# A change to a kernel

A Trainium2 kernel in raw Bass. Each change is traced through the code before it is run; then its result is given, and at the end why.

## The inputs

From the reference program:

~~~python
D_MODEL = 1024
BATCH = 1
SEQ = 256
DEPTH = 1
DEC_BATCH = 1
DEC_SEQ = 1024
PAST_LEN = 512
GRID_W = 64
HEAD_DIM = 128
N_HEADS = D_MODEL // HEAD_DIM
N_KV_HEADS = N_HEADS // 4
Q_BLOCK = 128
ROPE_THETA = 10000.0
ATTN_W = N_HEADS * HEAD_DIM
KV_W = N_KV_HEADS * HEAD_DIM
POOL_WINDOWS = (2, 4, 8, 16)
POOL_GROUPS = len(POOL_WINDOWS)
POOL_W = D_MODEL // 2
POOL_GC = POOL_W // POOL_GROUPS
IN_W = ATTN_W + 2 * KV_W + POOL_W + 2 * D_MODEL
N_EXP_GROUPS = 4
EXP_PER_GROUP = 4
N_EXPERTS = N_EXP_GROUPS * EXP_PER_GROUP
TOP_K = 2
D_EXPERT = 256
EPS = 1e-6
kernel_name = "hybrid_diffusion_prefix_gqa_pool_hiermoe_step"
_drawn_inputs = setup_inputs
def setup_inputs(seed: int = 0) -> dict:
    key = jax.random.key(seed)
    ks = jax.random.split(key, 26)
    f32 = jnp.float32
    nrm = lambda k, shape, s: jax.random.normal(k, shape, f32) * s
    return {
        'x_prompt': nrm(ks[0], (BATCH, SEQ, D_MODEL), 1.0),
        'x_sample': nrm(ks[1], (DEC_BATCH, DEC_SEQ, D_MODEL), 1.0),
        'cache_k': nrm(ks[2], (DEC_BATCH, DEPTH, PAST_LEN, N_KV_HEADS, HEAD_DIM), 1.0),
        'cache_v': nrm(ks[3], (DEC_BATCH, DEPTH, PAST_LEN, N_KV_HEADS, HEAD_DIM), 1.0),
        'c': nrm(ks[4], (DEC_BATCH, D_MODEL), 1.0),
        'c_ctx': nrm(ks[5], (D_MODEL,), 1.0),
        'norm1_g': 1.0 + nrm(ks[6], (DEPTH, D_MODEL), 0.02),
        'norm2_g': 1.0 + nrm(ks[7], (DEPTH, D_MODEL), 0.02),
        'w_ada': nrm(ks[8], (DEPTH, D_MODEL, 6 * D_MODEL), 0.5 * D_MODEL ** -0.5),
        'b_ada': nrm(ks[9], (DEPTH, 6 * D_MODEL), 0.02),
        'w_in': nrm(ks[10], (DEPTH, D_MODEL, IN_W), D_MODEL ** -0.5),
        'q_norm_g': 1.0 + nrm(ks[11], (DEPTH, HEAD_DIM), 0.02),
        'k_norm_g': 1.0 + nrm(ks[12], (DEPTH, HEAD_DIM), 0.02),
        'w_pool': nrm(ks[13], (DEPTH, POOL_GROUPS, POOL_GC, POOL_GC), POOL_GC ** -0.5),
        'pool_scale': 1.0 + nrm(ks[14], (DEPTH, POOL_W), 0.02),
        'w_branch_a': nrm(ks[15], (DEPTH, ATTN_W, D_MODEL), ATTN_W ** -0.5),
        'w_branch_b': nrm(ks[16], (DEPTH, POOL_W, D_MODEL), POOL_W ** -0.5),
        'w_out': nrm(ks[17], (DEPTH, D_MODEL, D_MODEL), D_MODEL ** -0.5),
        'w_router_group': nrm(ks[18], (DEPTH, D_MODEL, N_EXP_GROUPS), D_MODEL ** -0.5),
        'w_router_expert': nrm(ks[19], (DEPTH, D_MODEL, N_EXPERTS), D_MODEL ** -0.5),
        'w_exp_gate': nrm(ks[20], (DEPTH, N_EXPERTS, D_MODEL, D_EXPERT), D_MODEL ** -0.5),
        'w_exp_up': nrm(ks[21], (DEPTH, N_EXPERTS, D_MODEL, D_EXPERT), D_MODEL ** -0.5),
        'w_exp_down': nrm(ks[22], (DEPTH, N_EXPERTS, D_EXPERT, D_MODEL), D_EXPERT ** -0.5),
        'final_norm_g': 1.0 + nrm(ks[23], (D_MODEL,), 0.02),
    }
def setup_inputs(seed=0):
    import zlib
    import numpy as np
    out = dict(_drawn_inputs(seed))
    spreads = {}
    factors = {'cache_k': 8.0,
     'cache_v': 8.0,
     'norm1_g': 2.887,
     'norm2_g': 5.567,
     'q_norm_g': 8.0,
     'k_norm_g': 3.092,
     'pool_scale': 8.0,
     'final_norm_g': 2.902}
    for name, (base, spread) in spreads.items():
        noise = np.random.default_rng([zlib.crc32(name.encode()), seed]).standard_normal(out[name].shape)
        drawn = base * np.exp(spread * noise) if base else spread * noise
        out[name] = __import__('jax').numpy.asarray(drawn.astype(out[name].dtype))
    for name, factor in factors.items():
        out[name] = (out[name] * factor).astype(out[name].dtype)
    return out
~~~

## The kernel

This version passes the check below. Parts that the changes do not touch are left out, as marked.

~~~python
from collections import namedtuple
from contextlib import ExitStack
import numpy as np
import concourse.bass as bass
from concourse import mybir
ALU = mybir.AluOpType
ACT = mybir.ActivationFunctionType
AX = mybir.AxisListType
F32 = mybir.dt.float32
F32R = mybir.dt.float32r
I32 = mybir.dt.int32
P = 128
D = 1024
CTX, LAT, PAST = 256, 1024, 512
TOK = CTX + LAT
TILES = TOK // P
CTX_TILES = CTX // P
KC = D // P
HEADS, KV, HD = 8, 2, 128
GRP = HEADS // KV
KEYS = TOK + PAST
KEY_TILES = KEYS // P
# ... lines 23 to 33 left out
XPW = 4 * PADW + TOK
# ... lines 35 to 41 left out
class Tally:
    def __init__(self, eng, sem):
        self.eng, self.sem, self.n, self.extra = eng, sem, 0, 0
    def step(self, ins):
        ins.then_inc(self.sem, 1)
        self.n += 1
        self.eng.wait_ge(self.sem, self.extra + self.n)
# ... lines 49 to 53 left out
def build(nc, io, last_block=99):
    with ExitStack() as ctx:
        base = (nc.sbuf_base + 31) // 32 * 32
        def at(name, shape, dt, off):
            return nc.alloc_sbuf_tensor_at(name, shape, dt, offset=base + off)
# ... lines 59 to 63 left out
        KB = 1024
        RA, RHL, RKV, RW, RS, RC = 0, 40 * KB, 120 * KB, 176 * KB, 200 * KB, 205 * KB
        psum = ctx.enter_context(nc.psum_tensor("psum", [P, 4096], F32))
# ... lines 67 to 71 left out
        ident = small("ident", [P, P])
        ones = small("ones", [P, P])
# ... lines 74 to 76 left out
        mods = small("mods", [P, 48, 2])
# ... lines 78 to 87 left out
        esum = small("esum", [P, 2, GRP])
        gate1 = small("gate1", [P, 4])
        einv = small("einv", [P, 2, GRP])
# ... lines 91 to 111 left out
        dpool = at("dpool", [P, 4, TOK], F32, RKV)
        qT = at("qT", [P, HEADS, TOK], F32, RA)
        cos = at("cos", [P, LAT], F32, RKV + 28 * KB)
        sin = at("sin", [P, LAT], F32, RKV + 32 * KB)
        rtmp = at("rtmp", [P, LAT], F32, RKV + 36 * KB)
        sq = [at(f"sq{j}", [P, TOK], F32, RKV + (40 + 5 * j) * KB) for j in range(2)]
# ... lines 118 to 124 stand in the diff
        s = {}
        for n in ("eps_r x_ss rs_used consts rope wpool_in icnt_in x_sq x_scaled xT_ps xT_outa xT_outd c_in c_sig c_silu fa_mm fa_rows fa_turn fa_mods ada_mm0 ada_mm1 ada_rows0 ada_rows1 ada_turn mods_r0 mods_r1 ada_in0 ada_in1 "
                  "mods_b h_raw h_hi_r h_lo_r w_in0 w_hi0 w_hi1 w_lo0 w_lo1 mm0 mm1 ps_free0 ps_free1 pad0 xp_in xp_used "
                  "d_done gate_r0 gate_r1 gate_st0 gate_st1 py_ps py_out py_st sq_r0 sq_r1 ss_mm rt_sq rt_r rs_mm rs_out q_raw q_sin q_cos q_fin "
                  "k_fin k_hi k_lo kout v_raw vout v_ps v_out_a v_out_d cache_in cache_hi cache_lo dve_c").split():
# ... lines 130 to 135 left out
        def pass_wait(pool):
            pool.sem_inc(passed, 1)
        par_sets = (0, 1536)
        AUX = (3072, 3584)
        ROWS_AT = AUX[0]
        FIRST = (0, 4, 1, 5, 2, 6, 3, 7)
# ... lines 142 to 148 stand in the diff
            def _(sp):
                sp.dma_start(cc[:], io["cvec"]).then_inc(s["c_in"], 16)
                for t in range(TILES):
                    sp.dma_start(xt[:, t, :], io["x"][t]).then_inc(x_in[t], 16)
                    if t == 0:
                        sp.dma_start(ident[:], io["ident"]).then_inc(s["consts"], 16)
# ... lines 155 to 162 left out
                def load_w(n):
                    sp.wait_ge(s["w_lo1"], n)
                    sp.dma_start(w_raw[:], io["w_in"][bass.ds(n, 1)].rearrange("o p k n -> p (o k) n")).then_inc(s["w_in0"], 16)
                def load_ada(n, j):
# ... lines 167 to 170 left out
                    sp.dma_start(ada[j][:], io["w_ada"][bass.ds(2 * n + j, 1)].rearrange("o p k n -> p (o k) n")).then_inc(s[f"ada_in{j}"], 16)
# ... lines 172 to 176 left out
                for c in range(4):
                    if c:
                        sp.wait_ge(s["xp_used"], c)
                    sp.dma_start(icnt[:], io["icnt"][c:c + 1, :].broadcast_to([P, TOK])).then_inc(s["icnt_in"], 16)
                    if c == 1:
                        load_w(2)
                def store_gate(i, j):
                    sp.wait_ge(s[f"gate_r{j}"], i + 1)
                    sp.dma_start(io["gates"][bass.ds(2 * i + j, 1)].rearrange("o p n -> p (o n)"), gst[j][:]).then_inc(s[f"gate_st{j}"], 16)
# ... lines 186 to 206 left out
                    sp.wait_ge(s["q_raw"], HEADS + j + 1)
                    sp.dma_start(io["out_k"][j], kraw[j][:, 0:CTX]).then_inc(s["kout"], 16)
                for j in range(2):
# ... lines 210 to 217 stand in the diff
                for j in range(2):
                    sp.wait_ge(s[f"gate_st{j}"], 16 * GATE_PAIRS)
                sp.wait_ge(s["cache_in"], 32)
            @block.tensor
            def _(pe):
# ... lines 223 to 330 left out
                def spread(n, j):
                    pe.wait_ge(s["rt_r"], 2 * n + j + 1)
                    pe.wait_ge(s["rs_out"], 2 * (2 * n + j))
                    for t in range(TILES):
                        a = par_sets[j] + TOK + t * P if t < CTX_TILES else AUX[0] + (t - CTX_TILES) * P
                        mm = pe.transpose(psum[:, a:a + P], rt[:, t:t + 1].broadcast_to([P, P]), ident[:])
                    mm.then_inc(s["rs_mm"], 1)
# ... lines 338 to 345 left out
                for j in range(2):
                    pe.wait_ge(s["v_raw"], j + 1)
                    for q, (g, w) in enumerate(GROUPS):
                        n = 3 * j + q
# ... lines 350 to 356 stand in the diff
                        mm.then_inc(s["v_ps"], 1)
            @block.scalar
            def _(act):
                def act_out(t):
                    act.wait_ge(s["xT_ps"], t + 1)
                    nc.scalar.copy(xnT[:, 0:4, t * P:(t + 1) * P],
# ... lines 363 to 380 left out
                def split(n, j):
                    act.wait_ge(s["w_in0"], 16 * (n + 1))
                    act.wait_ge(s[f"mm{j}"], n)
                    nc.scalar.copy(w_hi[j][:], w_raw[:, :, j * P:(j + 1) * P]).then_inc(s[f"w_hi{j}"], 1)
                split(0, 0)
                split(0, 1)
                for k in range(KC):
                    act.wait_ge(s["h_raw"], k + 1)
                    nc.scalar.copy(h_hi[:, k, :], xnT[:, k, :]).then_inc(s["h_hi_r"], 1)
                for n in range(XP_PAIRS):
                    for j in range(2):
# ... lines 392 to 400 left out
                        act.sem_inc(s[f"ps_free{j}"], 1)
                with act.Fori(0, GATE_PAIRS) as i:
                    for j in range(2):
# ... lines 404 to 407 left out
                        act.sem_inc(s[f"ps_free{j}"], 1)
# ... lines 409 to 424 left out
                def root(n, j):
                    act.wait_ge(s["ss_mm"], 2 * n + j + 1)
                    act.wait_ge(s["rs_mm"], 2 * n + j)
                    nc.scalar.activation(rt[:], psum[:, par_sets[j] + TOK:par_sets[j] + TOK + TILES], ACT.Sqrt,
                                         bias=eps[:], scale=1.0 / HD).then_inc(s["rt_sq"], 1)
                    act.wait_ge(s["rs_mm"], 2 * n + j + 1)
                    act.wait_ge(s["rs_used"], 2 * n + j)
                    nc.scalar.copy(rsb[:, 0:CTX], psum[:, par_sets[j] + TOK:par_sets[j] + TOK + CTX]).then_inc(s["rs_out"], 1)
                    nc.scalar.copy(rsb[:, CTX:TOK], psum[:, AUX[0]:AUX[0] + LAT]).then_inc(s["rs_out"], 1)
# ... lines 434 to 443 left out
                for j in range(2):
                    act.wait_ge(s["k_fin"], j + 1)
                    nc.scalar.copy(kT_hi[:, j, 0:TOK], kraw[j][:]).then_inc(s["k_hi"], 1)
                act.wait_ge(s["k_lo"], 2)
                act.wait_ge(s["kout"], 32)
                for j in range(2):
                    act.wait_ge(s[f"mm{j}"], V0 + 1)
                    if j == 1:
                        act.wait_ge(s["mm1"], V0 + 1)
# ... lines 453 to 463 stand in the diff
                    pool.wait_ge(s[f"w_hi{j}"], n + 1)
                    nc.gpsimd.tensor_tensor(w_lo[j][:], w_raw[:, :, j * P:(j + 1) * P], w_hi[j][:], ALU.subtract).then_inc(s[f"w_lo{j}"], 1)
                split(0, 0)
                split(0, 1)
                for n in range(1, G0 + 1):
                    split(n, 0)
# ... lines 470 to 483 left out
                for j in range(2):
                    pool.wait_ge(s["k_hi"], j + 1)
                    nc.gpsimd.tensor_tensor(kT_lo[:, j, 0:TOK], kraw[j][:], kT_hi[:, j, 0:TOK], ALU.subtract).then_inc(s["k_lo"], 1)
                pool.wait_ge(s["cache_hi"], 1)
                nc.gpsimd.tensor_tensor(kT_lo[:, :, TOK:KEYS], kc_raw[:], kT_hi[:, :, TOK:KEYS], ALU.subtract).then_inc(s["cache_lo"], 1)
            @block.vector
            def _(dve):
# ... lines 491 to 498 left out
                dve.sem_inc(s["eps_r"], 1)
# ... lines 500 to 506 left out
                dve.sem_inc(s["c_silu"], 1)
# ... lines 508 to 522 left out
                def first_mods(i):
# ... lines 524 to 526 left out
                    dve.sem_inc(s["fa_mods"], 1)
# ... lines 528 to 538 left out
                def low(k):
                    dve.wait_ge(s["h_hi_r"], k + 1)
                    nc.vector.tensor_tensor(h_lo[:, k, :], xnT[:, k, :], h_hi[:, k, :], ALU.subtract).then_inc(s["h_lo_r"], 1)
# ... lines 542 to 572 left out
                def loop_mods(n, j):
                    dve.wait_ge(s["ada_turn"], 2 * (n - 4) + j + 1)
                    own.step(turned_mods(bass.ds(4 * n + 2 * j, 2)))
                    dve.sem_inc(s[f"mods_r{j}"], 1)
# ... lines 577 to 582 left out
                dve.sem_inc(s["ada_rows1"], 1)
                dve.sem_inc(s["mods_r1"], 1)
                for c in range(4):
# ... lines 586 to 588 left out
                    lo, hi = 1, XPW
                    own.step(nc.vector.tensor_tensor(win[0][:, 1:XPW], src[:, 0:XPW - 1], src[:, 1:XPW], ALU.add))
                    src, sh = win[0], 1
                    for d in range(c):
                        dst = win[(d + 1) % 2]
                        lo, hi = lo + sh, hi - sh
# ... lines 595 to 602 left out
                    dve.sem_inc(s["xp_used"], 1)
# ... lines 604 to 606 left out
                    dve.sem_inc(s["d_done"], 1)
# ... lines 608 to 614 left out
                dve.sem_inc(s["mods_b"], 1)
                def norm_rope(n, j, dst_all, dst_parts):
# ... lines 617 to 620 left out
                    dve.sem_inc(s["rt_r"], 1)
# ... lines 622 to 625 left out
                    dve.sem_inc(s[f"ps_free{j}"], 1)
                    dve.sem_inc(s["rs_used"], 1)
                    dve.sem_inc(s["q_raw"], 1)
# ... lines 629 to 631 left out
                    dve.sem_inc(s["q_sin"], 1)
# ... lines 633 to 638 left out
                with dve.Fori(0, Q_PAIRS) as i:
                    own.enter(i, 24)
                    for j in range(2):
                        h = bass.ds(2 * i + j, 1)
                        norm_rope(i, j, qT[:, h, :].rearrange("p o n -> p (o n)"),
                                  lambda a, b: qT[a:b, h, CTX:TOK].rearrange("p o n -> p (o n)"))
                        dve.sem_inc(s["q_fin"], 1)
                    own.leave(Q_PAIRS)
# ... lines 647 to 670 stand in the diff
                  "mg_hi mg_lo_d mg_lo_p wo_in wo_hi0 wo_hi1 wo_lo0 wo_lo1 mmO0 mmO1 ost_r0 ost_r1 o_turn o_add "
                  "x_in dve_c act_c").split():
            s["m_" + n] = sem("b3_" + n)
# ... lines 674 to 688 stand in the diff
            return Unit(u, kv, (qt + CTX_TILES) * P, None, LAT_KEYS, CTX)
        units = [latent(u, u // 8)._replace(par=u % 2) for u in range(16)]
        short = [Unit(z, z // 2, z % 2 * P, 0, CTX, 0) for z in range(4)]
# ... lines 692 to 698 stand in the diff
            return 12 * x.u + 3 * g
        def chunks(x, g):
            return range(3 * g, 3 * g + 3)
        def over_units(eng, head, block_, after, tail, own=None, per=0, short_score=lambda z: None, short_norm=lambda z: None,
                       short_turn=lambda z: None, short_value=lambda z: None):
            def step(w, x, n):
                for g in range(GRP):
                    block_(w, g)
                    after(x, g)
                    if g < GRP - 1:
                        head(x, g + 1)
                if n is not None:
                    head(n, 0)
                tail(w)
            for g in range(GRP + 1):
                head(units[g // GRP], g % GRP)
                if g:
                    short_turn(g - 1)
                if g < GRP:
                    short_score(g)
                    after(units[0], g)
                if g:
                    short_value(g - 1)
                if g < GRP:
                    short_norm(g)
            for kv in range(KV):
                with eng.Fori(0, 3) as i:
                    if own:
                        own.enter(i, per)
                    for r in (1, 2):
                        w, x, n = (latent(2 * i + 8 * kv + r + d, kv)._replace(par=(r + d) % 2) for d in (-1, 0, 1))
                        step(w, x, n)
                    if own:
                        own.leave(3)
                for u in ((7, 8) if kv == 0 else (15,)):
                    step(units[u - 1], units[u], units[u + 1] if u < 15 else None)
            for g in range(GRP):
# ... lines 736 to 744 stand in the diff
                sp.dma_start(wm_raw[:], io["w_merge"][0]).then_inc(s["m_wm_in"], 16)
                x = io["x"].rearrange("t p d -> (t p) d")
# ... lines 747 to 751 left out
            def _(pe):
                def head(x, g):
                    if g == 0:
                        pe.wait_ge(s["a_q_lo_r"], x.u + 1)
                    pe.wait_ge(s["a_exped"], 4 * x.u + g)
                    for b in range(3):
                        o = psum[:, SC + 512 * b:SC + 512 * (b + 1)]
                        k = slice(x.key0 + 512 * b, x.key0 + 512 * (b + 1))
                        pe.matmul(o, q_hi[x.par][:, g, :], kT_hi[:, x.kv, k], start=True, stop=False)
                        pe.matmul(o, q_hi[x.par][:, g, :], kT_lo[:, x.kv, k], start=False, stop=False)
# ... lines 762 to 781 stand in the diff
                        mm.then_inc(s[f"a_turned{b}"], 1)
# ... lines 783 to 790 stand in the diff
                    pe.wait_ge(s["c_exped"], GRP * z)
                    for g in range(GRP):
                        o = psum[:, SS + CTX * g:SS + CTX * (g + 1)]
                        pe.matmul(o, sq_hi[:, g, :], kT_hi[:, x.kv, 0:CTX], start=True, stop=False)
                        pe.matmul(o, sq_hi[:, g, :], kT_lo[:, x.kv, 0:CTX], start=False, stop=False)
                        mm = pe.matmul(o, sq_lo[:, g, :], kT_hi[:, x.kv, 0:CTX], start=False, stop=True)
# ... lines 797 to 804 stand in the diff
                        mm.then_inc(s["c_turned"], 1)
# ... lines 806 to 815 stand in the diff
                def head(x, g):
                    act.wait_ge(s["a_neg_max"], 4 * x.u + g + 1)
                    if g == 0 and (not isinstance(x.u, int) or x.u > 1):
                        for b in range(3):
                            act.wait_ge(s[f"a_turned{b}"], 4 * x.u - 4)
                    nc.scalar.activation(prob[x.par][:, g, 0:x.keys], psum[:, SC:SC + x.keys], ACT.Exp, bias=nmax[:, x.par, g:g + 1],
                                         scale=SCALE, accum_out=esum[:, x.par, g:g + 1]).then_inc(s["a_exped"], 1)
# ... lines 823 to 835 stand in the diff
                    for g in range(GRP):
# ... lines 837 to 844 stand in the diff
                    nc.scalar.copy(qT[:, x.kv * GRP:(x.kv + 1) * GRP, x.tok:x.tok + P],
                                   psum[:, SV:SV + 512].rearrange("p (h n) -> p h n", n=P)).then_inc(s["c_pv_out"], 1)
                over_units(act, head, block_, lambda x, g: None, tail, short_score=short_score, short_turn=short_turn, short_value=short_value)
            @block.gpsimd
            def _(pool):
                def split(x):
                    if not isinstance(x.u, int) or x.u > 1:
                        pool.wait_ge(s["a_scored"], 12 * x.u - 12)
                    q = qT[:, x.kv * GRP:(x.kv + 1) * GRP, bass.ds(x.tok, P)]
                    pass_wait(pool)
                    nc.gpsimd.tensor_copy(q_hi[x.par][:], q).then_inc(s["a_q_hi_r"], 1)
                    pool.wait_ge(s["a_q_hi_r"], x.u + 1)
                    pass_wait(pool)
                    nc.gpsimd.tensor_tensor(q_lo[x.par][:], q, q_hi[x.par][:], ALU.subtract).then_inc(s["a_q_lo_r"], 1)
                def head(x, g):
                    if g == 0:
                        split(x)
                def short_score(z):
                    x = short[z]
                    pool.wait_ge(s["c_scored"], z)
                    q = qT[:, x.kv * GRP:(x.kv + 1) * GRP, x.tok:x.tok + P]
                    nc.gpsimd.tensor_copy(sq_hi[:], q).then_inc(s["c_q_hi"], 1)
                    pool.wait_ge(s["c_q_hi"], z + 1)
                    nc.gpsimd.tensor_tensor(sq_lo[:], q, sq_hi[:], ALU.subtract).then_inc(s["c_q_lo"], 1)
# ... lines 869 to 878 stand in the diff
                def head(x, g):
                    for b in range(3):
                        dve.wait_ge(s["a_scored"], banks_scored(x, g) + b + 1)
                        ins = nc.vector.reduce_max(rmax[:, b:b + 1], psum[:, SC + 512 * b:SC + 512 * (b + 1)], AX.X)
                    own.step(ins)
                    own.step(nc.vector.reduce_max(rmax[:, 3:4], rmax[:, 0:3], AX.X))
# ... lines 885 to 897 stand in the diff
                    own.step(nc.vector.reduce_max(short_max_[:], psum[:, SS:SS + GRP * CTX].rearrange("p (g k) -> p g k", k=CTX), AX.X))
                    nc.vector.tensor_scalar(short_nmax[:], short_max_[:], -SCALE, None, ALU.mult).then_inc(s["c_neg_max"], 1)
                def short_norm(z):
                    dve.wait_ge(s["c_exped"], GRP * (z + 1))
                    dve.wait_ge(s["c_normed"], z)
# ... lines 903 to 911 stand in the diff
            @block.sync
            def _(sp):
                def load_wm(n):
                    sp.wait_ge(s["m_wm_lo1"], n)
                    sp.dma_start(wm_raw[:], io["w_merge"][bass.ds(n, 1)].rearrange("o p k n -> p (o k) n")).then_inc(s["m_wm_in"], 16)
                def load_wo(n):
                    sp.wait_ge(s["m_wo_lo1"], n)
                    sp.dma_start(wo_raw[:], io["w_out"][bass.ds(n, 1)].rearrange("o p k n -> p (o k) n")).then_inc(s["m_wo_in"], 16)
# ... lines 920 to 923 left out
                def load_gates(n, j):
                    sp.dma_start(merged[:, bass.ds(2 * n + j, 1), :].rearrange("p o n -> p (o n)"),
                                 io["gates"][bass.ds(2 * n + j, 1)].rearrange("o p n -> p (o n)")).then_inc(s[f"m_ga_in{j}"], 16)
                    sp.wait_ge(s["m_merged"], 2 * n + j)
                    sp.dma_start(stage[:], io["gates"][bass.ds(2 * n + j + KC, 1)].rearrange("o p n -> p (o n)")).then_inc(s["m_gb_in"], 16)
# ... lines 929 to 945 left out
            def _(pe):
# ... lines 947 to 978 left out
                def turn(n, j):
                    pe.wait_ge(s[f"m_ost_r{j}"], 2 * n + 2)
                    for q, (g, w) in enumerate(GROUPS):
                        m = 6 * n + 3 * j + q
                        bank = AUX[(3 * j + q) % 2]
                        pe.wait_ge(s["m_o_add"], m - 1) if not isinstance(m, int) or m > 1 else None
# ... lines 985 to 1001 left out
            def _(act):
                def split_wm(n, j):
                    act.wait_ge(s["m_wm_in"], 16 * (n + 1))
                    act.wait_ge(s["m_mmB"], 2 * n - 1 + j) if not isinstance(n, int) or n else None
                    nc.scalar.copy(wm_hi[j][:], wm_raw[:, :, j * P:(j + 1) * P]).then_inc(s[f"m_wm_hi{j}"], 1)
                for k in range(KC):
                    nc.scalar.copy(h_hi[:, k, :], qT[:, k, :]).then_inc(s["m_at_hi"], 1)
                act.wait_ge(s["m_pl_in"], 16)
                for k in range(4):
                    nc.scalar.copy(pool_hi[:, k, :], pool_raw[:, k, :]).then_inc(s["m_pl_hi"], 1)
# ... lines 1012 to 1015 left out
                def split_wo(n, j):
                    act.wait_ge(s["m_wo_in"], 16 * (n + 1))
                    act.wait_ge(s[f"m_mmO{j}"], n)
                    nc.scalar.copy(wo_hi[j][:], wo_raw[:, :, j * P:(j + 1) * P]).then_inc(s[f"m_wo_hi{j}"], 1)
# ... lines 1020 to 1023 left out
                for k in range(KC):
                    act.wait_ge(s["m_merged"], k + 1)
                    nc.scalar.copy(h_hi[:, k, :], merged[:, k, :]).then_inc(s["m_mg_hi"], 1)
# ... lines 1027 to 1048 left out
            def _(pool):
                def split_wm(n, j):
                    pool.wait_ge(s[f"m_wm_hi{j}"], n + 1)
                    nc.gpsimd.tensor_tensor(wm_lo[j][:], wm_raw[:, :, j * P:(j + 1) * P], wm_hi[j][:], ALU.subtract).then_inc(s[f"m_wm_lo{j}"], 1)
                for k in H_LO_POOL:
                    pool.wait_ge(s["m_at_hi"], k + 1)
                    nc.gpsimd.tensor_tensor(h_lo[:, k, :], qT[:, k, :], h_hi[:, k, :], ALU.subtract).then_inc(s["m_at_lo_p"], 1)
# ... lines 1056 to 1071 left out
            def _(dve):
# ... lines 1073 to 1196 left out
        with nc.Block() as block:
            @block.sync
            def _(sp):
# ... lines 1200 to 1208 left out
            def _(pe):
# ... lines 1210 to 1257 left out
            def _(act):
# ... lines 1259 to 1278 left out
            def _(pool):
                pool.wait_ge(s["r_consts"], 16)
                nc.gpsimd.tensor_copy(before_r[:], tabs["before"]).then_inc(s["r_tabs"], 1)
# ... lines 1282 to 1289 left out
            def _(dve):
# ... lines 1291 to 1398 left out
        with nc.Block() as block:
            @block.sync
            def _(sp):
# ... lines 1402 to 1426 left out
            def _(pool):
# ... lines 1428 to 1451 left out
            def _(pe):
# ... lines 1453 to 1499 left out
                def step(i, r, more=2):
                    if more > 0:
                        gate_up(i, r + 1)
                    turn_hidden(i, r)
                    if more > 1:
                        turn(i + (r + 2) // 4, (r + 2) % 4)
                    down(i, r)
# ... lines 1507 to 1511 left out
            def _(act):
# ... lines 1513 to 1538 left out
                def step(i, r, more=2):
                    hidden_high(i, r)
                    if more > 1:
                        x_high(i + (r + 2) // 4, (r + 2) % 4)
                    if more > 0:
                        sigmoid(i, r + 1)
                    y_out(i, r)
                    if r % 2 and not isinstance(i, int):
                        gu_high(i + 1, r // 2)
                    if r % 2 == 0 and more > 1:
                        dn_high(i + (r + 2) // 4, (r + 2) // 2 % 2)
# ... lines 1550 to 1556 left out
            def _(dve):
# ... lines 1558 to 1585 left out
                def step(i, r, more=2):
                    hidden_low(i, r)
                    if more > 1:
                        x_low(i + (r + 2) // 4, (r + 2) % 4)
                    if more > 0:
                        hidden(i, r + 1)
                    y_out(i, r)
                    if r % 2 and not isinstance(i, int):
                        gu_low(i + 1, r // 2)
                    if r % 2 == 0 and more > 1:
                        dn_low(i + (r + 2) // 4, (r + 2) // 2 % 2)
# ... lines 1597 to 1607 left out
        with nc.Block() as block:
            @block.gpsimd
            def _(pool):
# ... lines 1611 to 1625 left out
            def _(pe):
# ... lines 1627 to 1648 left out
            def _(act):
# ... lines 1650 to 1662 left out
            def _(dve):
# ... lines 1664 to 1671 left out
            def _(sp):
# ... lines 1673 to 1688 left out
        with nc.Block() as block:
            @block.gpsimd
            def _(pool):
# ... lines 1692 to 1703 left out
            def _(act):
# ... lines 1705 to 1718 left out
            def _(dve):
# ... lines 1720 to 1747 left out
            def _(sp):
# ... lines 1749 to 1820 left out
    io = {name: nc.dram_tensor("in_" + name, a.shape, f32, kind="ExternalInput").ap() for name, a in arrays.items()}
    for name, shape in (("y", (TOK, D)), ("out_k", (KV, HD, CTX)), ("out_v", (KV, HD, CTX))):
        io[name] = nc.dram_tensor(name, shape, f32, kind="ExternalOutput").ap()
    for name, shape in (("gates", (2 * KC, P, TOK)), ("poolT", (4, P, TOK)), ("h2d", (TOK, D)), ("ybuf", (SLOTS * P, D))):
        io[name] = nc.dram_tensor(name, shape, f32).ap()
# ... lines 1826 to 1829 left out
~~~

## The check

Each version is built for the chip and then run in the instruction-level simulator with its race detector on. The run must end, and the outputs must be finite and agree with the reference within bounds. A version can fail by a data race, a semaphore race, a deadlock, NaN or inf, wrong values, a read of memory that it has not written, or a refusal by the build. The simulator fills memory that was never written with NaN and refuses most reads of bytes that still belong to an earlier tile.

## Change 1, to the kernel above

~~~diff
--- before.py
+++ after.py
@@ -118,7 +118,9 @@
         rsb = at("rsb", [P, TOK], F32, RKV + 50 * KB)
         kT_hi = at("kT_hi", [P, KV, KEYS], F32R, RKV)
         kT_lo = at("kT_lo", [P, KV, KEYS], F32R, RKV + 14 * KB)
-        vals = at("vals", [P, KEY_TILES, KV * HD], F32, RKV + 28 * KB)
+        v_hi = at("v_hi", [P, KEY_TILES, KV * HD], F32R, RKV + 28 * KB)
+        v_lo = at("v_lo", [P, KEY_TILES, KV * HD], F32R, RKV + 42 * KB)
+        vc_raw = at("vc_raw", [P, PAST // P, KV * HD], F32, RHL + 16 * KB)
         kraw = [stage, at("kraw1", [P, TOK], F32, RKV + 40 * KB)]
         vraw = [stage, at("vraw1", [P, TOK], F32, RHL)]
         kc_raw = at("kc_raw", [P, KV, PAST], F32, RHL + 8 * KB)
@@ -142,7 +144,8 @@
         X_BUFS = 4
         def v_chunk(n):
             j, (g, w) = n // 3, GROUPS[n % 3]
-            return (vals[:, g // P:(g + w) // P, j * HD:(j + 1) * HD],
+            v = (slice(None), slice(g // P, (g + w) // P), slice(j * HD, (j + 1) * HD))
+            return (v_hi[v], v_lo[v],
                     psum[:, AUX[n % 2]:AUX[n % 2] + w].rearrange("p (t d) -> p t d", d=P))
         with nc.Block() as block:
             @block.sync
@@ -210,8 +213,7 @@
                     sp.wait_ge(s["v_raw"], j + 1)
                     if j == 1:
                         sp.dma_start(kc_raw[:], io["cache_k"]).then_inc(s["cache_in"], 16)
-                        sp.wait_ge(s["k_fin"], 2)
-                        sp.dma_start(vals[:, TILES:KEY_TILES, :], io["cache_v"]).then_inc(s["cache_in"], 16)
+                        sp.dma_start(vc_raw[:], io["cache_v"]).then_inc(s["cache_in"], 16)
                     sp.dma_start(io["out_v"][j], vraw[j][:, 0:CTX]).then_inc(s["vout"], 16)
                 sp.wait_ge(s["kout"], 32)
                 sp.wait_ge(s["vout"], 32)
@@ -350,7 +352,7 @@
                         if n == 0:
                             pe.wait_ge(s["rs_out"], 20)
                         if n >= 2:
-                            pe.wait_ge(s["v_out_d" if n % 2 else "v_out_a"], n // 2)
+                            pe.wait_ge(s["v_out_d"], n - 1)
                         for r in range(w // P):
                             mm = pe.transpose(psum[:, AUX[n % 2] + r * P:AUX[n % 2] + (r + 1) * P],
                                               vraw[j][:, g + r * P:g + (r + 1) * P], ident[:])
@@ -453,11 +455,13 @@
                     nc.scalar.copy(vraw[j][:], psum[:, par_sets[j]:par_sets[j] + TOK]).then_inc(s["v_raw"], 1)
                 act.wait_ge(s["q_fin"], HEADS)
                 act.wait_ge(s["k_fin"], 2)
-                for n in range(0, 6, 2):
-                    act.wait_ge(s["v_ps"], n + 1)
-                    nc.scalar.copy(*v_chunk(n)).then_inc(s["v_out_a"], 1)
                 act.wait_ge(s["cache_in"], 32)
                 nc.scalar.copy(kT_hi[:, :, TOK:KEYS], kc_raw[:]).then_inc(s["cache_hi"], 1)
+                for n in range(6):
+                    hi, _, turned = v_chunk(n)
+                    act.wait_ge(s["v_ps"], n + 1)
+                    nc.scalar.copy(hi, turned).then_inc(s["v_out_a"], 1)
+                nc.scalar.copy(v_hi[:, TILES:KEY_TILES, :], vc_raw[:]).then_inc(s["cache_hi"], 1)
             @block.gpsimd
             def _(pool):
                 def split(n, j):
@@ -647,24 +651,27 @@
                 for j in range(2):
                     norm_rope(4, j, kraw[j][:], lambda a, b: kraw[j][a:b, CTX:TOK])
                     dve.sem_inc(s["k_fin"], 1)
-                for n in range(1, 6, 2):
-                    dve.wait_ge(s["v_ps"], n + 1)
-                    nc.vector.tensor_copy(*v_chunk(n)).then_inc(s["v_out_d"], 1)
+                for n in range(6):
+                    hi, lo, turned = v_chunk(n)
+                    dve.wait_ge(s["v_out_a"], n + 1)
+                    nc.vector.tensor_tensor(lo, turned, hi, ALU.subtract).then_inc(s["v_out_d"], 1)
+                dve.wait_ge(s["cache_hi"], 2)
+                nc.vector.tensor_tensor(v_lo[:, TILES:KEY_TILES, :], vc_raw[:], v_hi[:, TILES:KEY_TILES, :], ALU.subtract).then_inc(s["v_out_d"], 1)
         if last_block == 1:
-            return dict(vals=vals, qT=qT, kT_hi=kT_hi, kT_lo=kT_lo, mods=mods)
+            return dict(v_hi=v_hi, v_lo=v_lo, qT=qT, kT_hi=kT_hi, kT_lo=kT_lo, mods=mods)
         nc.clear_and_free_semaphores(early)
         nc.all_engine_barrier()
         pool_hi = at("pool_hi", [P, 4, TOK], F32R, RKV)
         pool_lo = at("pool_lo", [P, 4, TOK], F32R, RKV + 20 * KB)
         pool_raw = at("pool_raw", [P, 4, TOK], F32, RKV + 20 * KB)
         KM = KC + 4
-        wm_hi = [at(f"wm_hi{j}", [P, KM, P], F32R, RKV + (42 + 12 * j) * KB) for j in range(2)]
-        wm_lo = [at(f"wm_lo{j}", [P, KM, P], F32R, RKV + (48 + 12 * j) * KB) for j in range(2)]
+        wm_hi = [at(f"wm_hi{j}", [P, KM, P], F32R, o) for j, o in enumerate((RW, RKV + 42 * KB))]
+        wm_lo = [at(f"wm_lo{j}", [P, KM, P], F32R, o) for j, o in enumerate((RW + 6 * KB, RKV + 48 * KB))]
         wm_raw = at("wm_raw", [P, KM, PAIR], F32, RW + 12 * KB)
         merged = at("merged", [P, KC, TOK], F32, RA)
         wo_raw = at("wo_raw", [P, KC, PAIR], F32, RW + 12 * KB)
-        wo_hi = [at(f"wo_hi{j}", [P, KC, P], F32R, RKV + (42 + 8 * j) * KB) for j in range(2)]
-        wo_lo = [at("wo_lo0", [P, KC, P], F32R, RKV + 46 * KB), at("wo_lo1", [P, KC, P], F32R, RW + 20 * KB)]
+        wo_hi = [at(f"wo_hi{j}", [P, KC, P], F32R, RW + 8 * j * KB) for j in range(2)]
+        wo_lo = [at(f"wo_lo{j}", [P, KC, P], F32R, RW + (4 + 16 * j) * KB) for j in range(2)]
         ost = [stage, at("ost1", [P, TOK], F32, RKV)]
         x1 = at("x1", [P, TILES, D], F32, RA)
         for n in ("wm_in wm_hi0 wm_hi1 wm_lo0 wm_lo1 at_hi at_lo_d at_lo_p pl_in pl_hi pl_lo ga_in0 ga_in1 gb_in mmA mmB a_out b_out merged "
@@ -674,15 +681,22 @@
         H_LO_POOL = (3, 7)
         lo_before = [sum(k not in H_LO_POOL for k in range(n)) for n in range(KC + 1)]
         prob = [at(f"prob{j}", [P, GRP, LAT_KEYS], F32, RHL + 24 * j * KB) for j in range(2)]
-        probT = [[at(f"probT{b}_{j}", [P, GRP * P], F32, RHL + (48 + 4 * b + 2 * j) * KB) for j in range(2)] for b in range(3)]
+        pT_hi = [[at(f"pT_hi{b}_{j}", [P, GRP * P], F32R, RHL + (48 + 4 * b + 2 * j) * KB) for j in range(2)] for b in range(3)]
+        pT_lo = [[at(f"pT_lo{b}_{j}", [P, GRP * P], F32R, RHL + (68 + 4 * b + 2 * j) * KB) for j in range(2)] for b in range(3)]
+        inv_hi = at("inv_hi", [P, GRP], F32R, RS + 4 * KB + 512)
+        inv_lo = at("inv_lo", [P, GRP], F32R, RS + 4 * KB + 544)
+        dg_hi = at("dg_hi", [P, GRP, P], F32R, RS)
+        dg_lo = at("dg_lo", [P, GRP, P], F32R, RS + 2 * KB)
+        inv_row = at("inv_row", [P, GRP, P], F32, RS)
+        ones_q = at("ones_q", [P, P], F32R, RS + 4 * KB)
         q_hi = [at(f"q_hi{j}", [P, GRP, P], F32R, RHL + (60 + 4 * j) * KB) for j in range(2)]
         q_lo = [at(f"q_lo{j}", [P, GRP, P], F32R, RHL + (62 + 4 * j) * KB) for j in range(2)]
         SC, TP, PV = 0, 1536, 3072
         SCALE = HD ** -0.5
-        for n in ("q_hi_r q_lo_r scored neg_max exped normed turned0 turned1 turned2 t_out0 t_out1 t_out2 "
-                  "pv0 pv1 pv2 pv_unit pv_out dve_c fill").split():
+        for n in ("q_hi_r q_lo_r scored neg_max exped inv ones dg spread row turned0 turned1 turned2 t_hi0 t_hi1 t_hi2 t_lo0 t_lo1 t_lo2 "
+                  "pv_unit pv_out dve_c fill").split():
             s["a_" + n] = sem("b2_" + n)
-        for n in "q_hi q_lo scored neg_max exped normed turned out_a out_d pv pv_out".split():
+        for n in "q_hi q_lo scored neg_max exped normed turned out_hi out_lo pv pv_out".split():
             s["c_" + n] = sem("b2_short_" + n)
         def latent(u, kv):
             qt = u - 8 * kv
@@ -692,7 +706,8 @@
         sq_hi = at("sq_hi", [P, GRP, P], F32R, RW)
         sq_lo = at("sq_lo", [P, GRP, P], F32R, RW + 2 * KB)
         sprob = at("sprob", [P, GRP, CTX], F32, RW + 4 * KB)
-        sprobT = [at(f"sprobT{c}", [P, GRP * P], F32, RW + (8 + 2 * c) * KB) for c in range(2)]
+        sT_hi = [at(f"sT_hi{c}", [P, GRP * P], F32R, RW + (8 + 2 * c) * KB) for c in range(2)]
+        sT_lo = [at(f"sT_lo{c}", [P, GRP * P], F32R, RHL + (42 + 2 * c) * KB) for c in range(2)]
         def uses(x, g):
             return 4 * x.u + g
         def banks_scored(x, g):
@@ -736,9 +751,7 @@
                 block_(units[15], g)
             tail(units[15])
         SS, TC, SV = 1536, (2560, 3072), 3584
-        def turned_out(eng, copy, x, g, b, m):
-            eng.wait_ge(s[f"a_turned{b}"], m + 1)
-            copy(probT[b][g % 2][:], psum[:, TP + 512 * b:TP + 512 * b + 512]).then_inc(s[f"a_t_out{b}"], 1)
+        SPREAD = TP + 2 * 512
         with nc.Block() as block:
             @block.sync
             def _(sp):
@@ -762,20 +775,24 @@
                         pe.matmul(o, q_lo[x.par][:, g, :], kT_hi[:, x.kv, k], start=False, stop=True).then_inc(s["a_scored"], 1)
                 def values(x, c):
                     b, g = c % 3, c // 3
-                    m = uses(x, g)
-                    pe.wait_ge(s[f"a_t_out{b}"], m + 1)
-                    mm = pe.matmul(psum[:, PV + 512 * x.par:PV + 512 * x.par + 512], vals[:, x.key0 // P + c, x.kv * HD:(x.kv + 1) * HD],
-                                   probT[b][g % 2][:], start=(c == 0), stop=(c == x.keys // P - 1))
-                    mm.then_inc(s[f"a_pv{b}"], 1)
-                    if c == x.keys // P - 1:
-                        pe.wait_ge(s[f"a_pv{b}"], m + 1)
-                        pe.sem_inc(s["a_pv_unit"], 1)
+                    m, last = uses(x, g), c == x.keys // P - 1
+                    o = psum[:, PV + 512 * x.par:PV + 512 * x.par + 512]
+                    v = (slice(None), x.key0 // P + c, slice(x.kv * HD, (x.kv + 1) * HD))
+                    pe.wait_ge(s[f"a_t_hi{b}"], m + 1)
+                    pe.matmul(o, v_hi[v], pT_hi[b][g % 2][:], start=(c == 0), stop=False)
+                    pe.matmul(o, v_lo[v], pT_hi[b][g % 2][:], start=False, stop=False)
+                    pe.wait_ge(s[f"a_t_lo{b}"], m + 1)
+                    mm = pe.matmul(o, v_hi[v], pT_lo[b][g % 2][:], start=False, stop=last)
+                    if last:
+                        mm.then_inc(s["a_pv_unit"], 1)
                 def block_(x, g):
                     if g == 0:
-                        pe.wait_ge(s["a_normed"], 4 * x.u + 4)
+                        pe.wait_ge(s["a_exped"], 4 * x.u + 4)
                     for c in chunks(x, g):
                         b = c % 3
-                        pe.wait_ge(s[f"a_t_out{b}"], uses(x, g))
+                        pe.wait_ge(s[f"a_t_lo{b}"], uses(x, g))
+                        if c == 2 and (not isinstance(x.u, int) or x.u):
+                            pe.wait_ge(s["a_row"], x.u)
                         for h in range(GRP):
                             o = TP + 512 * b + h * P
                             mm = pe.transpose(psum[:, o:o + P], prob[x.par][:, h, c * P:(c + 1) * P], ident[:])
@@ -783,8 +800,15 @@
                         if c >= 3:
                             values(x, c - 3)
                 def tail(x):
-                    for c in range(x.keys // P)[-3:]:
-                        values(x, c)
+                    last = x.keys // P - 1
+                    values(x, last - 2)
+                    values(x, last - 1)
+                    pe.wait_ge(s["a_dg"], 2 * x.u + 2)
+                    pe.wait_ge(s["a_t_lo2"], uses(x, GRP - 1) + 1)
+                    pe.matmul(psum[:, SPREAD:SPREAD + 512], ones_q[:], dg_hi[:].rearrange("p h n -> p (h n)"), start=True, stop=False)
+                    pe.matmul(psum[:, SPREAD:SPREAD + 512], ones_q[:], dg_lo[:].rearrange("p h n -> p (h n)"),
+                              start=False, stop=True).then_inc(s["a_spread"], 1)
+                    values(x, last)
                 def short_score(z):
                     x = short[z]
                     pe.wait_ge(s["c_q_lo"], z + 1)
@@ -797,8 +821,7 @@
                     mm.then_inc(s["c_scored"], 1)
                 def short_turn(z):
                     pe.wait_ge(s["c_normed"], z + 1)
-                    pe.wait_ge(s["c_out_a"], z)
-                    pe.wait_ge(s["c_out_d"], z)
+                    pe.wait_ge(s["c_out_lo"], 2 * z)
                     for c in range(2):
                         for h in range(GRP):
                             mm = pe.transpose(psum[:, TC[c] + h * P:TC[c] + (h + 1) * P], sprob[:, h, c * P:(c + 1) * P], ident[:])
@@ -806,10 +829,16 @@
                 def short_value(z):
                     x = short[z]
                     pe.wait_ge(s["c_pv_out"], z)
-                    for c, copied in enumerate(("c_out_a", "c_out_d")):
-                        pe.wait_ge(s[copied], z + 1)
-                        mm = pe.matmul(psum[:, SV:SV + 512], vals[:, c, x.kv * HD:(x.kv + 1) * HD], sprobT[c][:], start=(c == 0), stop=(c == 1))
+                    o = psum[:, SV:SV + 512]
+                    for c in range(2):
+                        v = (slice(None), c, slice(x.kv * HD, (x.kv + 1) * HD))
+                        pe.wait_ge(s["c_out_hi"], 2 * z + c + 1)
+                        pe.matmul(o, v_hi[v], sT_hi[c][:], start=(c == 0), stop=False)
+                        pe.matmul(o, v_lo[v], sT_hi[c][:], start=False, stop=False)
+                        pe.wait_ge(s["c_out_lo"], 2 * z + c + 1)
+                        mm = pe.matmul(o, v_hi[v], sT_lo[c][:], start=False, stop=(c == 1))
                     mm.then_inc(s["c_pv"], 1)
+                pe.wait_ge(s["a_ones"], 1)
                 over_units(pe, head, block_, lambda x, g: None, tail, short_score=short_score, short_turn=short_turn, short_value=short_value)
             @block.scalar
             def _(act):
@@ -823,13 +852,11 @@
                 def block_(x, g):
                     for c in chunks(x, g):
                         b, m = c % 3, uses(x, g)
-                        if b == 1:
-                            continue
-                        turned_out(act, nc.scalar.copy, x, g, b, m)
+                        act.wait_ge(s[f"a_turned{b}"], m + 1)
+                        nc.scalar.copy(pT_hi[b][g % 2][:], psum[:, TP + 512 * b:TP + 512 * b + 512]).then_inc(s[f"a_t_hi{b}"], 1)
                 def tail(x):
-                    act.wait_ge(s["a_pv_unit"], x.u + 1)
-                    nc.scalar.copy(qT[:, x.kv * GRP:(x.kv + 1) * GRP, bass.ds(x.tok, P)],
-                                   psum[:, PV + 512 * x.par:PV + 512 * x.par + 512].rearrange("p (h n) -> p h n", n=P)).then_inc(s["a_pv_out"], 1)
+                    act.wait_ge(s["a_spread"], x.u + 1)
+                    nc.scalar.copy(inv_row[:].rearrange("p h n -> p (h n)"), psum[:, SPREAD:SPREAD + 512]).then_inc(s["a_row"], 1)
                 def short_score(z):
                     act.wait_ge(s["c_neg_max"], z + 1)
                     act.wait_ge(s["c_turned"], 2 * z)
@@ -837,8 +864,9 @@
                         nc.scalar.activation(sprob[:, g, :], psum[:, SS + CTX * g:SS + CTX * (g + 1)], ACT.Exp, bias=short_nmax[:, g:g + 1],
                                              scale=SCALE, accum_out=short_sum[:, g:g + 1]).then_inc(s["c_exped"], 1)
                 def short_turn(z):
-                    act.wait_ge(s["c_turned"], 2 * z + 1)
-                    nc.scalar.copy(sprobT[0][:], psum[:, TC[0]:TC[0] + 512]).then_inc(s["c_out_a"], 1)
+                    for c in range(2):
+                        act.wait_ge(s["c_turned"], 2 * z + c + 1)
+                        nc.scalar.copy(sT_hi[c][:], psum[:, TC[c]:TC[c] + 512]).then_inc(s["c_out_hi"], 1)
                 def short_value(z):
                     x = short[z]
                     act.wait_ge(s["c_pv"], z + 1)
@@ -869,10 +897,22 @@
                 def short_value(z):
                     if z == len(short) - 1:
                         pool.wait_ge(s["m_wm_in"], 16)
+                        pool.wait_ge(s["c_pv"], len(short))
                         nc.gpsimd.tensor_copy(wm_hi[0][:], wm_raw[:, :, 0:P]).then_inc(s["m_wm_hi0"], 1)
                         pool.wait_ge(s["m_wm_hi0"], 1)
                         nc.gpsimd.tensor_tensor(wm_lo[0][:], wm_raw[:, :, 0:P], wm_hi[0][:], ALU.subtract).then_inc(s["m_wm_lo0"], 1)
-                over_units(pool, head, lambda x, g: None, lambda x, g: None, lambda x: None, short_score=short_score, short_value=short_value)
+                def spread(x, g):
+                    if g < GRP - 1:
+                        return
+                    pool.wait_ge(s["a_inv"], x.u + 1)
+                    if not isinstance(x.u, int) or x.u:
+                        pool.wait_ge(s["a_pv_out"], x.u)
+                    pass_wait(pool)
+                    for dg, inv in ((dg_hi, inv_hi), (dg_lo, inv_lo)):
+                        nc.gpsimd.tensor_tensor(dg[:], ident[:].unsqueeze(1).broadcast_to([P, GRP, P]), inv[:].unsqueeze(2).broadcast_to([P, GRP, P]),
+                                                ALU.mult).then_inc(s["a_dg"], 1)
+                nc.gpsimd.tensor_copy(ones_q[:], ones[:]).then_inc(s["a_ones"], 1)
+                over_units(pool, head, lambda x, g: None, spread, lambda x: None, short_score=short_score, short_value=short_value)
             @block.vector
             def _(dve):
                 own = Tally(dve, s["a_dve_c"])
@@ -885,13 +925,26 @@
                     nc.vector.tensor_scalar(nmax[:, x.par, g:g + 1], rmax[:, 3:4], -SCALE, None, ALU.mult).then_inc(s["a_neg_max"], 1)
                 def block_(x, g):
                     for c in chunks(x, g):
-                        if c % 3 == 1:
-                            turned_out(dve, nc.vector.tensor_copy, x, g, 1, uses(x, g))
+                        b, m = c % 3, uses(x, g)
+                        dve.wait_ge(s[f"a_t_hi{b}"], m + 1)
+                        nc.vector.tensor_tensor(pT_lo[b][g % 2][:], psum[:, TP + 512 * b:TP + 512 * b + 512], pT_hi[b][g % 2][:],
+                                                ALU.subtract).then_inc(s[f"a_t_lo{b}"], 1)
                 def after(x, g):
-                    dve.wait_ge(s["a_exped"], 4 * x.u + g + 1)
-                    own.step(nc.vector.reciprocal(einv[:, x.par, g:g + 1], esum[:, x.par, g:g + 1]))
-                    v = prob[x.par][:, g, 0:x.keys]
-                    nc.vector.tensor_scalar(v, v, einv[:, x.par, g:g + 1], None, ALU.mult).then_inc(s["a_normed"], 1)
+                    if g < GRP - 1:
+                        return
+                    dve.wait_ge(s["a_exped"], 4 * x.u + GRP)
+                    own.step(nc.vector.reciprocal(einv[:, x.par, :], esum[:, x.par, :]))
+                    if not isinstance(x.u, int) or x.u:
+                        dve.wait_ge(s["a_dg"], 2 * x.u)
+                    own.step(nc.vector.tensor_copy(inv_hi[:], einv[:, x.par, :]))
+                    own.step(nc.vector.tensor_tensor(inv_lo[:], einv[:, x.par, :], inv_hi[:], ALU.subtract))
+                    dve.sem_inc(s["a_inv"], 1)
+                def tail(x):
+                    dve.wait_ge(s["a_row"], x.u + 1)
+                    dve.wait_ge(s["a_pv_unit"], x.u + 1)
+                    nc.vector.tensor_tensor(qT[:, x.kv * GRP:(x.kv + 1) * GRP, bass.ds(x.tok, P)],
+                                            psum[:, PV + 512 * x.par:PV + 512 * x.par + 512].rearrange("p (h n) -> p h n", n=P),
+                                            inv_row[:], ALU.mult).then_inc(s["a_pv_out"], 1)
                 def short_score(z):
                     dve.wait_ge(s["c_scored"], z + 1)
                     dve.wait_ge(s["c_neg_max"], z)
@@ -903,9 +956,10 @@
                     own.step(nc.vector.reciprocal(short_inv[:], short_sum[:]))
                     nc.vector.tensor_tensor(sprob[:], sprob[:], short_inv[:].unsqueeze(2).broadcast_to([P, GRP, CTX]), ALU.mult).then_inc(s["c_normed"], 1)
                 def short_turn(z):
-                    dve.wait_ge(s["c_turned"], 2 * z + 2)
-                    nc.vector.tensor_copy(sprobT[1][:], psum[:, TC[1]:TC[1] + 512]).then_inc(s["c_out_d"], 1)
-                over_units(dve, head, block_, after, lambda x: None, own, 24, short_score, short_norm, short_turn)
+                    for c in range(2):
+                        dve.wait_ge(s["c_out_hi"], 2 * z + c + 1)
+                        nc.vector.tensor_tensor(sT_lo[c][:], psum[:, TC[c]:TC[c] + 512], sT_hi[c][:], ALU.subtract).then_inc(s["c_out_lo"], 1)
+                over_units(dve, head, block_, after, tail, own, 22, short_score, short_norm, short_turn)
         if last_block == 2:
             return dict(qT=qT)
         with nc.Block() as block:
~~~

### Trace

1. Diff, hunk by hunk.
- `vals` becomes `v_hi` (RKV+28 KB) and `v_lo` (RKV+42 KB), with a staging buffer `vc_raw` (RHL+16 KB).
- `v_chunk` returns hi, lo and a PSUM view in `AUX[n % 2]`.
- sync: `cache_v` goes to `vc_raw`; its `k_fin` wait is gone.
- tensor, block 1: the `AUX` reuse wait becomes `v_out_d >= n - 1`.
- scalar and vector, block 1: scalar copies all six hi chunks and the cache; vector subtracts for the lo parts.
- `wm_hi/lo` and `wo_hi/lo` move, partly into RW.
- New `pT_hi/lo`, `sT_hi/lo`, `inv_hi/lo`, `dg_hi/lo`, `inv_row`, `ones_q`; the `a_` and `c_` semaphores are renamed.
- Attention: unnormalised probabilities, three matmuls per value chunk, and a row of inverse sums spread through `SPREAD` (2560, bank 5).
- gpsimd gains `spread` as its `after`; vector gains `tail`; vector's per-trip count goes from 24 to 22.

2. Space in RKV. 14 tiles x 256 x 4 = 14336 B = 14 KB for each of `v_hi` and `v_lo`. `kT_hi` takes 0..14, `kT_lo` 14..28, `v_hi` 28..42, `v_lo` 42..56, and RW begins at 176 = 120 + 56 KB. It fits exactly.

3. Does `v_lo` overwrite something live? Its tiles 0..2 lie on `kraw1` (RKV+40..45). Vector writes after `v_out_a`, and scalar reaches those copies only after `act.wait_ge(s["k_lo"], 2)` and `act.wait_ge(s["kout"], 32)`, so both readers of `kraw1` have finished. Tiles 8..13 lie on `rsb`, which is used in `norm_rope`; the scalar copies wait `k_fin >= 2`, posted after each `norm_rope`. The inner lines of `norm_rope` are left out, but `k_fin` follows its call.

4. `vc_raw` covers 16..20 KB of RHL, where `kc_raw` is at 8..12 and `vraw1` at 0..5. Its DMA waits `v_raw >= 2`, behind `mm0` and `mm1` at V0+1. Both cache DMAs post to `cache_in`, and every wait asks for the full 32. The Trainium skill's DMA page warns that a partial count on a shared semaphore proves nothing, and no partial count is used here.

5. `AUX` reuse in block 1. Chunk 2 waits `v_out_d >= 1`, which is chunk 0's subtraction in the same bank; chunk 5 waits 4, which is chunk 3. Vector waits for scalar's `v_out_a` at n+1, so scalar and vector do not read one bank together. The subtraction has one PSUM input, which the PSUM page of the Trainium skill allows. `cache_hi` goes 1, then 2, from scalar alone; the gpsimd wait for 1 is met by the kT copy. Closed.

6. Short units. `sT_lo` at RHL+42..46 lies on `prob[1][:, 3, 0:1024]` (prob1 starts at 24 KB, 6 KB per g). The first write there is scalar's `head(unit 1, 3)` in the first loop trip. Scalar's `short_value(3)` precedes it and waits `c_pv >= 4`, so the last read of `sT_lo` is over. `wm_hi[0]` and `wm_lo[0]` at RW+0..12 cover `sq_hi`, `sq_lo`, `sprob` and `sT_hi`; the added `pool.wait_ge(s["c_pv"], len(short))` orders that write.

7. Count of vector's `Tally`: `head` steps twice per g, giving 8 per unit; `after` steps 3 times per unit. 11 x 2 = 22 agrees with the new argument.

8. RS: `dg_hi` 0..2 KB, `dg_lo` 2..4, `ones_q` 4096..4608, `inv_hi` at 4608 and `inv_lo` at 4640, all inside 5 KB. `inv_row` shares `dg_hi`'s bytes. Scalar writes it after `a_spread` (tensor has read both dg buffers), and gpsimd may write the next dg only after `pool.wait_ge(s["a_pv_out"], x.u)`. The bytes are guarded. Can that wait always be met, given where each engine performs its part?

9. Prologue of `over_units`. At g=3 gpsimd runs `spread(units[0], 3)`: it waits `a_inv >= 1`, skips the `a_pv_out` wait because u is the int 0, and posts `a_dg` to 2. At g=4 it runs `head(units[1], 0)`, which splits unit 1 and brings `a_q_lo_r` to 2. It then runs `short_value(3)`, whose `c_pv` wait needs tensor's short work, which tensor reaches without further gpsimd work. The prologue finishes.

10. First loop trip, kv=0, i=0, r=1: w=0, x=1, n=2. The order in `step` is the same for every engine: for each g, `block_(w, g)`, `after(x, g)`, `head(x, g+1)`; then `head(n, 0)`; then `tail(w)`.
- gpsimd: `spread(1, 0..2)` return at once, and `head(1, 1..3)` do nothing because g is not 0. `spread(1, 3)` waits `a_inv >= 2`, then `a_pv_out >= 1` (x.u is a loop value, so the guard is taken). Only after this does `head(2, 0)` call `split(2)`, which brings `a_q_lo_r` to 3.
- vector: `after(1, 3)` posts `a_inv` 2 (its `a_dg >= 2` is met). `head(2, 0)` then waits `a_scored >= 25`. Only after this does `tail(0)` run, holding the sole printed increment of `a_pv_out`; scalar's old one was removed.
- tensor: after `block_(0, 3)` and `head(1, 3)` it enters `head(2, 0)`, where g == 0 gives `pe.wait_ge(s["a_q_lo_r"], x.u + 1)`, that is 3. Its `tail(0)`, holding the `a_spread` increment, comes after.

11. Suspicion: do these waits form a loop? gpsimd waits for `a_pv_out >= 1`, due from vector's `tail(0)`. Vector stands before that tail, in `head(2, 0)`, waiting for unit 2's scores. Tensor cannot produce them, because it waits for `a_q_lo_r >= 3`. That count comes from `split(2)`, behind gpsimd's blocked `spread(1, 3)`.

A second path closes it as well: `tail(0)` on vector needs `a_row >= 1`, from scalar after `a_spread >= 1`, from tensor's `tail(0)`, which stands behind tensor's own `head(2, 0)`.

12. Could another supplier break it? Before `split(2)`, `a_q_lo_r` has only the increments of units 0 and 1, so it is 2. `a_pv_out` is 0: the short units post `c_pv_out`, a different name. The gpsimd call passes `head, lambda, spread, lambda`, so `spread` is indeed `after`, ahead of `head(n, 0)`. No timing changes the counts. The cycle is certain on every schedule.

13. Remaining places. Tensor's `a_row >= x.u` before turning c=2 guards bank 5 after the spread, and vector's `a_t_lo2` wait before the spread guards its transposes. The last `tail` has no `head` after it, but it is never reached. The `wo` moves belong to a later block, also unreached; left-out lines there do not matter.

14. Weighing. Block 1 and the prologue of attention close on their waits, and the new operands printed there are legal F32/F32R mixes for their engines. The one fault found is the circular wait in the first loop step among gpsimd, tensor and vector. It does not depend on timing and comes before any output of the latent units. The forecast is a hang in the first trip of the attention loop.

Verdict before the run: it deadlocks (chance of passing: 3 in 100).

### Result

The version deadlocked.

~~~text
DeadlockException: Deadlock detected!
simulate(): machine quiescent with 6 timeline(s) still parked — deadlock:
  Core 0: DVE waits for PE, PE waits for PL, PL waits for DVE.
  The program has branches, so an instruction said to be still to come may never run.
  Core 0: DVE is stuck at I-5201 (TensorReduce, kernel.py:922): b2_scored (Sem139) is 24 and must be >= 25. PE I-2950 (Matmult, kernel.py:775) adds 1 on each pass of its loop, and PE is stuck in that loop at I-9642; 80 more instructions would add to it.
  Core 0: PE is stuck at I-9642 (FusedRegOps, just before kernel.py:773): b2_q_lo_r (Sem138) is 2 and must be >= 3. PL I-4830 (TensorTensor, kernel.py:886) would add 1, but comes 9 instructions after I-4808, where PL is stuck; 5 more instructions would add to it.
  Core 0: PL is stuck at I-4808 (EventSemaphore, just before kernel.py:912): b2_pv_out (Sem157) is 0 and must be >= 1. DVE I-5220 (TensorTensor, kernel.py:945) would add 1, but comes 11 instructions after I-5201, where DVE is stuck; 7 more instructions would add to it.
  Core 0: ACT is stuck at I-4434 (RegisterAlu, just before kernel.py:850): b2_neg_max (Sem140) is 8 and must be >= 9. DVE I-5108 (TensorScalarPtr, kernel.py:925) adds 1 on each pass of its loop, and DVE is stuck in that loop at I-5201; 26 more instructions would add to it.
  ... the rest is left out
~~~

## Trying a fix

Steps 10 and 11 found this cycle: DVE's b2_scored 24 of 25, PE's b2_q_lo_r 2 of 3 and PL's b2_pv_out 0 of 1 are its three edges. ACT merely waits on DVE; the message is cut. `spread` must run for w, after `head(n, 0)`.

~~~diff
--- before.py
+++ after.py
@@ -902,7 +902,5 @@
                         pool.wait_ge(s["m_wm_hi0"], 1)
                         nc.gpsimd.tensor_tensor(wm_lo[0][:], wm_raw[:, :, 0:P], wm_hi[0][:], ALU.subtract).then_inc(s["m_wm_lo0"], 1)
-                def spread(x, g):
-                    if g < GRP - 1:
-                        return
+                def spread(x):
                     pool.wait_ge(s["a_inv"], x.u + 1)
                     if not isinstance(x.u, int) or x.u:
@@ -913,5 +911,5 @@
                                                 ALU.mult).then_inc(s["a_dg"], 1)
                 nc.gpsimd.tensor_copy(ones_q[:], ones[:]).then_inc(s["a_ones"], 1)
-                over_units(pool, head, lambda x, g: None, spread, lambda x: None, short_score=short_score, short_value=short_value)
+                over_units(pool, head, lambda x, g: None, lambda x, g: None, spread, short_score=short_score, short_value=short_value)
             @block.vector
             def _(dve):
~~~

As gpsimd's `tail`, `spread(w)` follows `split(n)` and needs only `a_inv` w+1 and `a_pv_out` w, both from earlier steps. Vector's `after(x, 3)` wants `a_dg` 2w+2, which that spread posts without waiting for vector. Every unit still gets one tail, and vector's 22 stands. The remaining risk is a fault in the latent loop or later blocks that the hang hid; the printed buffer guards recount as closed, so a pass is likely. Chance of passing: 83 in 100.

The patched version passed the check.

The run confirms the cure in the simulator (not run on a chip). The wait on `a_pv_out` stays and can now be met. "without waiting for vector" is false: `spread(w)` waits for `a_inv` and `a_pv_out`, both posted by vector, at counts due before it. Given up is the early start: unit 0's `spread` leaves the prologue. Both hunks form one edit. "must run for w" is too strict: `spread` run for x, but after `head(n, 0)`, would break this cycle too (not run), because `split(2)` would then come before the wait on `a_pv_out`.

## Why change 1 failed

The deciding rule comes from the code: each engine meets its waits in program order, so a wait can hold back the work on which its own increment depends. Before the change, gpsimd passed no `after` work, and `split` waited in the loop only for scores of earlier units and for its own copy (`a_q_hi_r`).

A chip would hang too (not run): the Trainium skill's page on hangs lists an unsatisfiable set of semaphore waits as a cause.

The trace in hindsight. The verdict was right, and steps 10 to 12 decided it.

Step 3 is false in "Tiles 8..13 lie on `rsb`": `rsb` covers RKV+50 to 55 KB and `v_lo` starts at 42 KB with 1 KB per tile, so tiles 8 to 12 lie on it. Its "both readers of `kraw1`" leaves out scalar's copy into `kT_hi`; the wait on `k_lo` covers that one too, because gpsimd waits for `k_hi` before it subtracts. Step 13 is false in "vector's `a_t_lo2` wait": the wait is tensor's, `pe.wait_ge(s["a_t_lo2"], uses(x, GRP - 1) + 1)`; vector increments that semaphore.

Step 3 also rested on the left-out body of `norm_rope`. The patched version's pass shows that the check finds no fault in the layout and counts on which steps 2 to 8 rest.

To carry over. When a new wait is put into one engine's callback of a software-pipelined loop, write out the callback order on every engine for the prologue, the looped steps and the last steps. Check that the increment it needs does not depend, directly or through other engines, on work this engine does after the wait, here the next unit's `split`.
